# A change to a kernel

A Trainium2 kernel in Tile. Each change is traced through the code before it is run; then its result is given, and at the end why.

## The reference

~~~python
import math
import jax, jax.numpy as jnp
from jax import lax
import numpy as np
D_MODEL = 1024
BATCH = 1
SEQ = 512
DEPTH = 1
CHUNK = 64
D_RNN = 1280
H_RNN = 16
RNN_BLOCK = D_RNN // H_RNN
CONV_A = 4
LRU_C = 8.0
H_ATT = 16
HEAD_DIM = 64
D_ATT = H_ATT * HEAD_DIM
Q_BLOCK = 128
D_FF = 3 * D_MODEL
CONV_F = 3
N_BRANCH = 2
D_IN = 2 * D_RNN + 3 * D_ATT + H_ATT + N_BRANCH * D_MODEL
RMS_EPS = 1e-6
kernel_name = "hybrid_rglru_forgetting_attn_convffn_block"
def rms_norm(x, gain):
    xf = x.astype(jnp.float32)
    y = xf * lax.rsqrt(jnp.mean(xf * xf, axis=-1, keepdims=True) + RMS_EPS)
    return (y * gain.astype(jnp.float32)).astype(x.dtype)
def causal_dwconv(x, w, b):
    k_w, c = w.shape
    y = lax.conv_general_dilated(
        x, w[:, None, :].astype(x.dtype), window_strides=(1,), padding=[(k_w - 1, 0)],
        dimension_numbers=("NWC", "WIO", "NWC"), feature_group_count=c)
    return y + b.astype(x.dtype)
def rg_lru(xc, w_a, b_a, w_x, b_x, lam):
    bsz, s, _ = xc.shape
    xb = xc.reshape(bsz, s, H_RNN, RNN_BLOCK)
    r = jax.nn.sigmoid(jnp.einsum("bshi,hij->bshj", xb, w_a).reshape(bsz, s, D_RNN) + b_a)
    i = jax.nn.sigmoid(jnp.einsum("bshi,hij->bshj", xb, w_x).reshape(bsz, s, D_RNN) + b_x)
    log_a = -LRU_C * r.astype(jnp.float32) * jax.nn.softplus(-lam.astype(jnp.float32))
    a = jnp.exp(log_a)
    b_term = jnp.sqrt(-jnp.expm1(2.0 * log_a)) * (i * xc).astype(jnp.float32)
    def combine(left, right):
        a1, h1 = left
        a2, h2 = right
        return a1 * a2, a2 * h1 + h2
    _, h = lax.associative_scan(combine, (a, b_term), axis=1)
    return h.astype(xc.dtype)
def forgetting_attention(q, k, v, f_logit):
    bsz, s, _ = q.shape
    q = q.reshape(bsz, s, H_ATT, HEAD_DIM).transpose(0, 2, 1, 3)
    k = k.reshape(bsz, s, H_ATT, HEAD_DIM).transpose(0, 2, 1, 3)
    v = v.reshape(bsz, s, H_ATT, HEAD_DIM).transpose(0, 2, 1, 3)
    cum = jnp.cumsum(jax.nn.log_sigmoid(f_logit.astype(jnp.float32)), axis=1).transpose(0, 2, 1)
    scale = 1.0 / math.sqrt(HEAD_DIM)
    outs = []
    for blk in range(s // Q_BLOCK):
        qs, qe = blk * Q_BLOCK, (blk + 1) * Q_BLOCK
        sc = jnp.einsum("bhqd,bhkd->bhqk", q[:, :, qs:qe], k[:, :, :qe]).astype(jnp.float32) * scale
        sc = sc + cum[:, :, qs:qe, None] - cum[:, :, None, :qe]
        allowed = jnp.arange(qe)[None, :] <= jnp.arange(qs, qe)[:, None]
        sc = jnp.where(allowed, sc, -jnp.inf)
        p = jax.nn.softmax(sc, axis=-1).astype(v.dtype)
        outs.append(jnp.einsum("bhqk,bhkd->bhqd", p, v[:, :, :qe]))
    o = jnp.concatenate(outs, axis=2)
    return o.transpose(0, 2, 1, 3).reshape(bsz, s, D_ATT)
def setup_inputs(seed: int = 0) -> dict:
    key = jax.random.key(seed)
    ks = jax.random.split(key, 24)
    f32 = jnp.float32
    nrm = lambda k, shape, fan_in: jax.random.normal(k, shape, f32) * (fan_in ** -0.5)
    gain = lambda k: 1.0 + 0.05 * jax.random.normal(k, (DEPTH, D_MODEL), f32)
    small = lambda k, shape: 0.01 * jax.random.normal(k, shape, f32)
    u = jax.random.uniform(ks[9], (DEPTH, D_RNN), f32, 0.9, 0.999)
    a0 = u ** (1.0 / LRU_C)
    lru_lambda = jnp.log(a0) - jnp.log1p(-a0)
    return {
        "x": jax.random.normal(ks[0], (BATCH, SEQ, D_MODEL), f32),
        "mix_norm_pre": gain(ks[1]),
        "mix_norm_post": gain(ks[2]),
        "w_in": nrm(ks[3], (DEPTH, D_MODEL, D_IN), D_MODEL),
        "conv_a_w": nrm(ks[4], (DEPTH, CONV_A, D_RNN), CONV_A),
        "conv_a_b": small(ks[5], (DEPTH, D_RNN)),
        "w_rg_a": nrm(ks[6], (DEPTH, H_RNN, RNN_BLOCK, RNN_BLOCK), RNN_BLOCK),
        "b_rg_a": small(ks[7], (DEPTH, D_RNN)),
        "w_rg_x": nrm(ks[8], (DEPTH, H_RNN, RNN_BLOCK, RNN_BLOCK), RNN_BLOCK),
        "b_rg_x": small(ks[10], (DEPTH, D_RNN)),
        "lru_lambda": lru_lambda,
        "b_forget": jax.random.uniform(ks[11], (DEPTH, H_ATT), f32, 1.0, 4.0),
        "b_merge": small(ks[12], (DEPTH, N_BRANCH, D_MODEL)),
        "w_proj_a": nrm(ks[13], (DEPTH, D_RNN, D_MODEL), D_RNN),
        "w_proj_b": nrm(ks[14], (DEPTH, D_ATT, D_MODEL), D_ATT),
        "w_out": nrm(ks[15], (DEPTH, D_MODEL, D_MODEL), D_MODEL),
        "ffn_norm_pre": gain(ks[16]),
        "ffn_norm_post": gain(ks[17]),
        "w_up": nrm(ks[18], (DEPTH, D_MODEL, 2 * D_FF), D_MODEL),
        "conv_f_w": nrm(ks[19], (DEPTH, CONV_F, 2 * D_FF), CONV_F),
        "conv_f_b": small(ks[20], (DEPTH, 2 * D_FF)),
        "w_down": nrm(ks[21], (DEPTH, D_FF, D_MODEL), D_FF),
    }
def reference(x, mix_norm_pre, mix_norm_post, w_in, conv_a_w, conv_a_b, w_rg_a, b_rg_a,
              w_rg_x, b_rg_x, lru_lambda, b_forget, b_merge, w_proj_a, w_proj_b, w_out,
              ffn_norm_pre, ffn_norm_post, w_up, conv_f_w, conv_f_b, w_down):
    offs = np.cumsum([D_RNN, D_RNN, D_ATT, D_ATT, D_ATT, H_ATT, D_MODEL]).tolist()
    for layer in range(DEPTH):
        h = rms_norm(x, mix_norm_pre[layer])
        proj = jnp.einsum("bsd,de->bse", h, w_in[layer])
        xa, ga, q, k, v, f_logit, g_a, g_b = jnp.split(proj, offs, axis=-1)
        xc = causal_dwconv(xa, conv_a_w[layer], conv_a_b[layer])
        hr = rg_lru(xc, w_rg_a[layer], b_rg_a[layer], w_rg_x[layer], b_rg_x[layer], lru_lambda[layer])
        y_a = jax.nn.gelu(ga) * hr
        y_b = forgetting_attention(q, k, v, f_logit + b_forget[layer])
        merged = (jax.nn.sigmoid(g_a + b_merge[layer, 0]) * jnp.einsum("bse,ed->bsd", y_a, w_proj_a[layer])
                  + jax.nn.sigmoid(g_b + b_merge[layer, 1]) * jnp.einsum("bse,ed->bsd", y_b, w_proj_b[layer]))
        mix_out = jnp.einsum("bsd,de->bse", merged, w_out[layer])
        x = x + rms_norm(mix_out, mix_norm_post[layer])
        h = rms_norm(x, ffn_norm_pre[layer])
        up = jnp.einsum("bsd,df->bsf", h, w_up[layer])
        up = causal_dwconv(up, conv_f_w[layer], conv_f_b[layer])
        gate, val = jnp.split(up, 2, axis=-1)
        ffn_out = jnp.einsum("bsf,fd->bsd", jax.nn.gelu(gate) * val, w_down[layer])
        x = x + rms_norm(ffn_out, ffn_norm_post[layer])
    return x
_drawn_inputs = setup_inputs
def setup_inputs(seed=0):
    import zlib
    import numpy as np
    out = dict(_drawn_inputs(seed))
    spreads = {}
    factors = {'b_rg_a': 40.017, 'b_rg_x': 24.726, 'b_merge': 8.0, 'conv_f_b': 6.921}
    for name, (base, spread) in spreads.items():
        noise = np.random.default_rng([zlib.crc32(name.encode()), seed]).standard_normal(out[name].shape)
        drawn = base * np.exp(spread * noise) if base else spread * noise
        out[name] = __import__('jax').numpy.asarray(drawn.astype(out[name].dtype))
    for name, factor in factors.items():
        out[name] = (out[name] * factor).astype(out[name].dtype)
    return out
~~~

## The kernel

This version passes the check below. Parts that the changes do not touch are left out, as marked.

~~~python
from contextlib import ExitStack
import concourse.bass as bass
import concourse.tile as tile
from concourse import mybir
from concourse.masks import make_identity
from concourse._compat import with_exitstack
F32 = mybir.dt.float32
F32R = mybir.dt.float32r
BF16 = mybir.dt.bfloat16
AF = mybir.ActivationFunctionType
ALU = mybir.AluOpType
AX = mybir.AxisListType
PSUM = bass.MemoryType.PSUM
P = 128
S = 512
D = 1024
KD = D // P
NT = S // P
DR = 1280
TR = DR // P
# ... lines 21 to 23 left out
H = 16
# ... lines 25 to 27 left out
B_XA, B_GA, B_Q, B_K, B_MA, B_MB, B_V = 0, 10, 20, 28, 36, 44, 52
O_XA, O_GA, O_Q, O_K, O_V, O_F, O_MA, O_MB = 0, 1280, 2560, 3584, 4608, 5632, 5648, 6672
C_CAW, C_CAB, C_BA, C_BX, C_LAM = 0, 40, 50, 60, 70
C_CFW, C_CFB, C_MA, C_MB, C_BF = 80, 224, 272, 280, 288
NC = 289
# ... lines 33 to 43 left out
PO = [0, 128, 384, 768, 1280]
# ... lines 45 to 47 left out
HT = 64
def turns(ap, d=HT):
    if ap.shape[-1] == 2 * d:
        return ap.rearrange("p (a i) -> p i a", a=2)
    return ap.rearrange("p (t a i) -> p t i a", a=2, i=d)
def parted(ap, d=HT):
    if ap.shape[-1] == 2 * d:
        return ap.rearrange("p (i a) -> p a i", a=2)
    return ap.rearrange("p (t i a) -> p t a i", a=2, i=d)
# ... lines 57 to 60 left out
def placed(ap, d=HT):
    if ap.shape[-1] == 2 * d:
        return ap.rearrange("p (a i) -> p a i", a=2)
    return ap.rearrange("p (t a i) -> p t a i", a=2, i=d)
# ... lines 65 to 82 left out
):
    nc = tc.nc
    act, dve, pool, pe = nc.scalar, nc.vector, nc.gpsimd, nc.tensor
    cpool = ctx.enter_context(tc.tile_pool(name="consts", bufs=1))
    wpool = ctx.enter_context(tc.tile_pool(name="weights", bufs=4))
    pstk = ctx.enter_context(ExitStack())
    pspools = [pstk.enter_context(tc.tile_pool(name="psum", bufs=8, space=PSUM, reuse_waits="tile"))]
    small = ctx.enter_context(tc.tile_pool(name="small", bufs=4))
    def bank(name):
        return pspools[-1].tile([P, 512], F32, tag="ps", name=name)
# ... lines 93 to 101 left out
    cpt = cpool.tile([P, NC], F32, name="cpt")
# ... lines 103 to 160 left out
    def rows(w, k):
        return w[k * P : (k + 1) * P, :], (D,)
    order = [(f"xa{t}", *cols(w_in, B_XA + t)) for t in range(TR)]
# ... lines 164 to 234 left out
    def log1p_exp_neg(z, tl):
        y = tl("y")
        dve.scalar_tensor_tensor(out=y, in0=z, scalar=-1.0, in1=z, op0=ALU.mult, op1=ALU.max)
        act.activation(out=y, in_=y, func=AF.Exp, scale=-1.0)
        d = tl("d")
        dve.tensor_scalar(out=d, in0=y, scalar1=2.0, scalar2=None, op0=ALU.add)
        dve.reciprocal(d, d)
        s = tl("s")
        dve.tensor_tensor(out=s, in0=y, in1=d, op=ALU.mult)
        dve.tensor_tensor(out=d, in0=s, in1=s, op=ALU.mult)
        dve.tensor_scalar(out=y, in0=d, scalar1=1.0 / 17.0, scalar2=None, op0=ALU.mult)
        for c in (15, 13, 11, 9, 7, 5, 3):
            dve.scalar_tensor_tensor(out=y, in0=y, scalar=1.0 / c, in1=d, op0=ALU.add, op1=ALU.mult)
        dve.scalar_tensor_tensor(out=s, in0=y, scalar=1.0, in1=s, op0=ALU.add, op1=ALU.mult)
        return s
    mstk = ExitStack()
    gstk = ExitStack()
    hpool = mstk.enter_context(tc.tile_pool(name="hT", bufs=1))
    hh = hpool.tile([P, KD, S], F32R, name="hh")
    hl = hpool.tile([P, KD, S], F32R, name="hl")
    vpools = [mstk.enter_context(tc.tile_pool(name="vy0", bufs=4, reuse_waits="tile"))]
# ... lines 256 to 280 left out
    KH, SH = KD // 2, S // 2
    def sub(out, a, b):
        dve.tensor_tensor(out=out, in0=a, in1=b, op=ALU.subtract)
# ... lines 284 to 292 left out
    class Pair:
# ... lines 294 to 351 left out
        def sums_lo(self, i):
            tl = wpool.tile([P, D], F32R, tag="wl", name=self.name(f"tl{i}"))
# ... lines 354 to 428 left out
    with ExitStack() as rg:
        rt, ixt, tt = {}, {}, {}
        last_act = [None]
        with ExitStack() as r0:
            xpool = r0.enter_context(tc.tile_pool(name="xc", bufs=6, reuse_waits="tile"))
            gwpool = r0.enter_context(tc.tile_pool(name="rgw", bufs=2, reuse_waits="tile"))
# ... lines 435 to 450 left out
            def gate_prep(t):
# ... lines 452 to 461 left out
                tl = None
# ... lines 463 to 466 left out
                else:
                    tl = gwpool.tile([P, S], F32R, tag="halo_l", name=f"halo_l{t}", bufs=1)
# ... lines 469 to 475 left out
            def gate_mm(t):
                n = HROWS[t]
                gh, gl, th, tl = gw.pop(t)
# ... lines 479 to 494 left out
            with tc.tile_pool(name="pre", bufs=2, side="right", reuse_waits="tile") as pre, ExitStack() as wp:
                wpre = wp.enter_context(tc.tile_pool(name="wpre", bufs=2, side="right", reuse_waits="tile"))
# ... lines 497 to 517 left out
                ones = xpool.tile([P, S], F32R, tag="xc", name="ones")
# ... lines 519 to 537 left out
                def scaled(t, g):
                    c = HALVES[g]
                    dve.scalar_tensor_tensor(out=xns[t][:, c], in0=xts[t][:, c], scalar=rss[t], in1=pgain[g],
                                             op0=ALU.mult, op1=ALU.mult)
                def turn(t, g):
                    ptr[t, g] = turn_block(xns[t], t, g, "p")
                def evac_hi(t, g):
                    lasts[0] = turned_hi(ptr[t, g], t, g, hh)
                def evac_lo(t, g):
                    lasts[1] = turned_lo(ptr[t, g], t, g, hh, hl)
                def half(i, c):
                    project_half(pss[i], us[i].parts(), hh, hl, c)
                def by_kind(i, c, kinds):
                    wh, wl = us[i].parts()
                    for n, (w, h, k0, k1) in enumerate(kinds):
                        for k in range(k0, k1):
                            pe.matmul(pss[i][:, c], (wh, wl)[w][:, k], turns((hh, hl)[h][:, k, c]),
# ... lines 555 to 563 left out
                for c in HALVES:
                    pool.tensor_tensor(out=us[0].wl[:, c], in0=us[0].raw[:, c], in1=us[0].wh[:, c].bitcast(F32),
                                       op=ALU.subtract)
# ... lines 567 to 598 left out
                for t in (2, 3):
                    project(pss[t], us[t].parts(), hh, hl)
                man.close()
                for i in lasts:
                    after.enter_context(tc.issue_after(i.ins))
                lm = pre.tile([P, TR], F32, name="lm", bufs=1)
                lam = cpt[:, C_LAM : C_LAM + TR]
                l1p = log1p_exp_neg(lam, lambda n: pre.tile([P, TR], F32, name=f"lp_{n}_sp", bufs=1))
                dve.tensor_scalar(out=lm, in0=lam, scalar1=-1.0, scalar2=0.0, op0=ALU.mult, op1=ALU.max)
                dve.scalar_tensor_tensor(out=lm, in0=l1p, scalar=2.0, in1=lm, op0=ALU.mult, op1=ALU.add)
                dve.tensor_scalar(out=sp4, in0=lm, scalar1=4.0, scalar2=None, op0=ALU.mult)
                dve.tensor_scalar(out=sp8, in0=lm, scalar1=-8.0, scalar2=None, op0=ALU.mult)
                dve.tensor_scalar(out=hb, in0=cpt[:, C_MA : C_MA + 2 * KD], scalar1=0.5, scalar2=None, op0=ALU.mult)
# ... lines 612 to 621 left out
            rpool = rg.enter_context(tc.tile_pool(name="rgate", bufs=TR, side="right", reuse_waits="tile"))
            for t in range(NF, TR + NF):
                u = unit(order[t][0])
                if t - 3 < TR:
                    gate_prep(t - 3)
                if t < TR:
                    ps = bank(f"xa{t}")
                    project(ps, u, hh, hl)
# ... lines 630 to 637 left out
                if t < TR:
                    conv_a(t, ps)
                    next(ga)
                    split_a(t)
                else:
                    next(ga)
                next(ga, None)
        after.close()
        vpools.append(mstk.enter_context(tc.tile_pool(name="vy1", bufs=4, reuse_waits="tile")))
        rg2 = rg.enter_context(ExitStack())
        tpool = rg2.enter_context(tc.tile_pool(name="rtanh", bufs=TR, side="right", reuse_waits="tile"))
        gpool = rg2.enter_context(tc.tile_pool(name="gelu", bufs=2, side="right", reuse_waits="tile"))
        def batch(ops):
            with tc.issue_after(last_act[0].ins):
                for op in ops:
                    last_act[0] = op()
        def rg_tanh(t):
            tt[t] = tpool.tile([P, S], F32, tag="tt", name=f"tt{t}")
            return lambda: act.activation(out=tt[t], in_=rt[t], func=AF.Tanh, scale=sp4[:, t : t + 1])
        def rg_exp(t):
            return lambda: act.activation(out=rt[t], in_=rt[t], func=AF.Exp, scale=sp8[:, t : t + 1])
        def rg_sqrt(t):
            return lambda: act.activation(out=tt[t], in_=tt[t], func=AF.Sqrt)
        def inflow(t):
            dve.scalar_tensor_tensor(out=ixt[t], in0=rt[t], scalar=1.0, in1=ixt[t], op0=ALU.add, op1=ALU.mult)
        def scan(t):
            dve.tensor_tensor(out=tt[t], in0=tt[t], in1=ixt[t], op=ALU.mult)
            dve.tensor_tensor_scan(out=ixt[t], data0=rt[t], data1=tt[t], initial=0.0, op0=ALU.mult, op1=ALU.add)
        gas, yh, yl = {}, {}, {}
        def gate_out(t):
            gl = gpool.tile([P, S], F32, tag="gelu", name=f"gelu{t}")
            batch([lambda: act.activation(out=gl, in_=gas[t], func=AF.Gelu_apprx_tanh)])
            dve.tensor_tensor(out=gl, in0=gl, in1=ixt[t], op=ALU.mult)
            yh[t] = rpool.tile([P, S], F32R, tag="r", name=f"yh{t}")
            yl[t] = rpool.tile([P, S], F32R, tag="ix", name=f"yl{t}")
# ... lines 673 to 688 stand in the diff
            gas[t] = bank(f"ga{t}")
            w = unit(f"ga{t}")
            project(gas[t], w, hh, hl)
            background(2, w)
            sq, sc = steps.get(t, ((), ()))
            batch([rg_sqrt(i) for i in sq])
            for i in sc:
                scan(i)
            for i in outs.get(t, ()):
# ... lines 698 to 732 stand in the diff
        gates = Halved("g", lambda e: w_in[(B_MA if e[:2] == "ma" else B_MB) + int(e[2])], hh, hl)
        GP = [(f"{w}{e}", f"{w}{e + 1}") for w in ("ma", "mb") for e in range(0, 8, 2)]
        gp = {}
        dstk = mstk.enter_context(ExitStack())
# ... lines 737 to 762 stand in the diff
                gp[0].sums_hi(0)
                gp[0].sums_lo(0)
            elif step == 15:
                gp[0].sums_hi(1)
                gp[0].sums_lo(1)
        pps = {}
        for step, (e, half) in enumerate(PA_ORDER):
            if half == 0:
                pps[e] = bank(f"pa{e}")
            wh, wl = unit(f"pa{e}_{half}", min(2, len(PA_ORDER) - step))
            for i in range(5):
                k = 5 * half + i
                mm3(pps[e], wh[:, i], wl[:, i], turns(yh[k], SH), turns(yl[k], SH), k == 0, k == TR - 1)
            background(1, (wh, wl))
            if half == 1:
                act.copy(pa[:, e], pps[e])
            early_sums(step)
# ... lines 780 to 784 left out
    def gate_use(name, tg):
        e = int(name[2])
        if name[:2] == "ma":
            dve.scalar_tensor_tensor(out=pa[:, e], in0=tg, scalar=1.0, in1=pa[:, e], op0=ALU.add, op1=ALU.mult)
        else:
            nc.sync.dma_start(gmb[e], tg)
    def held(name, ahead):
        ps = bank(name)
        project(ps, unit(name, ahead), hh, hl)
        return ps
    def gate_epilogue(b, which, step):
        if b and step < 2:
            name = b.tiles[which == "c"]
            if step == 0:
# ... lines 799 to 802 left out
    def prep_alloc(p):
        bias = []
        for h in (2 * p, 2 * p + 1):
            B = bpool.tile([P, PO[NT]], F32, tag="B", name=f"B{h}")
            nc.gpsimd.dma_start(B, cnd[h : h + 1, :].partition_broadcast(P))
            bias.append(B)
        for B in bias:
            for b in (3, 2, 1, 0):
                diag = B[:, PO[b + 1] - P : PO[b + 1]]
# ... lines 812 to 814 left out
    with ExitStack() as g2:
        spool = g2.enter_context(tc.tile_pool(name="gsums", bufs=1, side="right", reuse_waits="tile"))
        gates.sh = [spool.tile([P, KH, SH], F32R, name=f"gsh{i}") for i in range(4)]
        gates.sl = [spool.tile([P, KH, SH], F32R, name=f"gsl{i}") for i in range(4)]
        gp[1] = Pair(gates, 1, GP[1])
        man = g2.enter_context(ExitStack())
        man.enter_context(tc.manual_schedule())
        for i, f in enumerate((fq[3], fq[0], fq[2], fq[1])):
            act.copy(gates.sh[i], f)
            sub(gates.sl[i], f, gates.sh[i].bitcast(F32))
        hfstk.close()
        st0pool = splitstk.enter_context(tc.tile_pool(name="gsplit0", bufs=2, side="right", reuse_waits="tile"))
        st1pool = splitstk.enter_context(tc.tile_pool(name="gsplit1", bufs=2, side="right", reuse_waits="tile"))
        gates.stpools = [st0pool, st1pool]
        gates.subtract = True
        none = Nothing()
        p, n = gp[0], gp[1]
# ... lines 832 to 846 left out
        gp[2] = Pair(gates, 2, GP[2])
        def more(j):
            if j + 3 < len(GP):
                gp[j + 3] = Pair(gates, j + 3, GP[j + 3])
            elif j + 2 < len(GP):
                pass
            elif j + 2 == len(GP):
                fetch(where["q1"])
        for j in range(len(GP)):
            period(gp[j], gp.get(j - 1), gp.get(j + 1, none), gp.get(j + 2, none), gate_epilogue, lambda: more(j))
            gp.pop(j - 1, None)
        splitstk.close()
        sumstk.close()
        bpool = bstk.enter_context(tc.tile_pool(name="bias", bufs=2, reuse_waits="tile"))
        bias = prep_alloc(0)
        b = gp.pop(len(GP) - 1)
# ... lines 863 to 867 left out
    with ExitStack() as at:
        at.enter_context(bstk)
        apool = at.enter_context(tc.tile_pool(name="attn", bufs=2, reuse_waits="tile"))
        def halves(ps, name):
            hi = apool.tile([P, S], F32R, tag=f"{name[0]}h", name=f"h_{name}", bufs=1)
            lo = apool.tile([P, S], F32R, tag=f"{name[0]}l", name=f"l_{name}", bufs=1)
            rounded.append(act.copy(by_fours(hi), fours(ps)))
            dve.tensor_tensor(out=by_fours(lo), in0=fours(ps), in1=by_fours(hi.bitcast(F32)), op=ALU.subtract)
            return hi, lo
        def scores(p, q, k, bias):
            regs = []
            for h in (2 * p, 2 * p + 1):
                b02, b1, b3 = bank(f"s{h}a"), bank(f"s{h}b"), bank(f"s{h}c")
                regs.append([b02[:, 0:128], b1[:, 0:256], b02[:, 128:512], b3])
            for b in (3, 2, 1, 0):
                w = P * (b + 1)
                for i, (l, r) in enumerate(((0, 0), (0, 1), (1, 0))):
                    for j in range(2):
                        c = slice(HD * j, HD * (j + 1))
                        pe.matmul(regs[j][b], q[l][c, b * P : w], turns(k[r][c, 0:w]), start=i == 0, stop=i == 2)
            res = []
            for j in range(2):
                h = 2 * p + j
                Pt = apool.tile([P, PO[NT]], F32, tag="P", name=f"P{h}", bufs=4)
                mx = small.tile([P, NT], F32, tag="mx", name=f"mx{h}")
                sm = small.tile([P, NT], F32, tag="sm", name=f"sm{h}")
# ... lines 894 to 902 left out
                res.append((Pt, sm))
            return res
        def normalise(pts):
            for Pt, sm in pts:
                dve.reciprocal(sm, sm)
                for b in (3, 2, 0, 1):
                    w = P * (b + 1)
                    dve.tensor_scalar(out=Pt[:, PO[b] : PO[b] + w], in0=Pt[:, PO[b] : PO[b] + w],
                                      scalar1=sm[:, b : b + 1], scalar2=None, op0=ALU.mult)
        def pt(p, pts):
            blocks = [PO[b] + kb * P for kb in (0, 1, 3, 2) for b in range(kb, NT)]
            tbs = [[bank(f"pt{2 * p + j}_{half}") for half in range(2)] for j in range(2)]
            rest = [bank(f"pt{2 * p}_r{half}") for half in range(2)]
# ... lines 916 to 922 left out
            for j in range(2):
                h = 2 * p + j
                th = apool.tile([P, PO[NT]], F32R, tag="PTh", name=f"PTh{h}")
                tl = apool.tile([P, PO[NT]], F32R, tag="PTl", name=f"PTl{h}")
                thv, tlv = (a.rearrange("p (i h c) -> p i h c", h=2, c=HD) for a in (th, tl))
                for i0, i1, src, o in ((0, 8, tbs[j], 0), (8, 10, rest, P * j)):
                    for half in range(2):
                        ps = src[half][:, o : o + (i1 - i0) * HD].rearrange("p (i c) -> p i c", c=HD)
                        copied[p] = act.copy(thv[:, i0:i1, half], ps)
                        dve.tensor_tensor(out=tlv[:, i0:i1, half], in0=ps, in1=thv[:, i0:i1, half].bitcast(F32), op=ALU.subtract)
                res.append((th, tl))
            return res
        def av(p, pts):
            y = apool.tile([P, S], F32, tag="y", name=f"y{p}", bufs=2)
            tmp = apool.tile([P, S], F32, tag="ytmp", name=f"ytmp{p}", bufs=1)
            for j in range(2):
                th, tl = pts[j]
                po = bank(f"av{2 * p + j}")
                for kb in range(NT):
                    st = vt[p][:, kb, 2 * j : 2 * j + 2, :].rearrange("p a b -> p (a b)")
                    d = slice(PTO[kb], PTO[kb] + S - kb * P)
                    pe.matmul(po[:, kb * P :], st, turns(th[:, d]), start=kb == 0, stop=False)
                    pe.matmul(po[:, kb * P :], st, turns(tl[:, d]), start=False, stop=kb == NT - 1)
                r = slice(HD * j, HD * (j + 1))
                o = slice(HD * (1 - j), HD * (2 - j))
                act.copy(tmp[r], po[o])
                dve.tensor_tensor(out=y[r], in0=po[r], in1=tmp[r], op=ALU.add)
            yb[p] = vpools[p // 4].tile([P, 2, S], F32R, tag="vy", name=f"yb{p}")
            act.copy(yb[p][:, 0], y)
            dve.tensor_tensor(out=yb[p][:, 1], in0=y, in1=yb[p][:, 0].bitcast(F32), op=ALU.subtract)
        pb, pbw = {}, {}
        def pb_part(e, ks):
            if e not in pb:
                pb[e] = bank(f"pb{e}")
                with ExitStack() as held_back:
                    if e == 2:
                        held_back.enter_context(tc.issue_after(copied[KD - 2].ins))
                    pbw[e] = unit(f"pb{e}", 1)
            wh, wl = pbw[e]
            for k in ks:
                mm3(pb[e], wh[:, k], wl[:, k], turns(yb[k][:, 0]), turns(yb[k][:, 1]), k == 0, k == KD - 1)
        rounded, copied = [], {}
        def behind(name, ahead=2):
            with tc.issue_after(rounded[-1].ins):
# ... lines 967 to 969 left out
        for p in range(KD):
# ... lines 971 to 975 left out
            if 0 < p < KD - 1:
                pq = bank(f"q{p + 1}")
                project(pq, (unit if p > 1 else behind)(f"q{p + 1}"), hh, hl)
            elif p:
# ... lines 980 to 982 left out
            if p < KD - 1:
                pk = bank(f"k{p + 1}")
                project(pk, behind(f"k{p + 1}", 2 if p else 0), hh, hl)
# ... lines 986 to 1000 left out
        for e in range(2):
            for w in pbw[e]:
                pe.matmul(pb[e], w[:, i], turns(yb[i][:, 0]), start=False, stop=False)
        for e in range(2):
            pe.matmul(pb[e], pbw[e][0][:, i], turns(yb[i][:, 1]), start=False, stop=False)
        pb_part(2, range(KD - 1))
        av(KD - 1, pts)
    ustk = ExitStack()
    h2pool = ustk.enter_context(tc.tile_pool(name="h2T", bufs=1, side="right", reuse_waits="tile"))
    h2h = h2pool.tile([P, KD, S], F32R, name="h2h")
    h2l = h2pool.tile([P, KD, S], F32R, name="h2l")
    mgpool = gstk.enter_context(tc.tile_pool(name="merged", bufs=1, side="right", reuse_waits="tile"))
# ... lines 1013 to 1019 left out
    dstk.close()
    for e in range(2):
        tg_load(e)
    for e in range(KD):
        tg_load(e + 2)
        pb_part(e, range(KD - 1 if e < 3 else 0, KD))
        tg = tgs[e]
        dve.scalar_tensor_tensor(out=tg, in0=tg, scalar=1.0, in1=pb[e], op0=ALU.add, op1=ALU.mult)
        pool.tensor_tensor(out=tg, in0=tg, in1=pa[:, e], op=ALU.add)
        act.copy(placed(mh[:, e]), parted(tg))
        dve.tensor_tensor(out=placed(ml[:, e]), in0=parted(tg), in1=placed(mh[:, e].bitcast(F32)), op=ALU.subtract)
    mstk.close()
    fstk = ctx.enter_context(ExitStack())
# ... lines 1033 to 1038 stand in the diff
            for hf in halves:
                c = slice(512 * hf, 512 * hf + 512)
                dst = acc[t][hf]
                pe.matmul(dst, ah[:, tok], turns(wh[:, c], SH), start=k == 0, stop=False)
                pe.matmul(dst, ah[:, tok], turns(wl[:, c], SH), start=False, stop=False)
                pe.matmul(dst, al[:, tok], turns(wh[:, c], SH), start=False, stop=k == nk - 1)
    ups = Halved("", lambda e: w_up[int(e[2:])], h2h, h2l)
    def up_pair(j):
        return Pair(ups, j, (f"up{j}", f"up{j + JF}"))
    turned, scaled2 = {}, {}
    with ExitStack() as mix:
        wfpools = [mix.enter_context(tc.tile_pool(name="wfirst0", bufs=1, reuse_waits="tile"))]
        wfpools.append(mix.enter_context(tc.tile_pool(name="wfirst1", bufs=1, reuse_waits="tile")))
        npool = mix.enter_context(tc.tile_pool(name="norm", bufs=2, reuse_waits="tile"))
        special["up0"], special[f"up{JF}"] = wfpools
        hf = npool.tile([P, KD, S], F32, name="hf", bufs=1)
        gb = [npool.tile([P, D], F32, name=f"gain{i}", bufs=1) for i in range(2)]
        nstk = ExitStack()
        n2pool = nstk.enter_context(tc.tile_pool(name="norm2", bufs=2, reuse_waits="tile"))
        for i in range(2):
            nc.sync.dma_start(gb[i], gains[i + 1 : i + 2, :].partition_broadcast(P))
        def mix_norm(t, acc):
            u = n2pool.tile([P, D], F32, tag="u", name=f"u{t}")
            xn = n2pool.tile([P, D], F32, tag="xn", name=f"xn2_{t}")
            s2 = small.tile([P, 2], F32, tag="s2", name=f"s2_mix{t}")
            for i, c in enumerate(HALVES):
                act.activation(out=xn[:, c], in_=acc[t][i], func=AF.Square, accum_out=s2[:, i : i + 1])
                dve.tensor_tensor(out=u[:, c], in0=acc[t][i], in1=gb[0][:, c], op=ALU.mult)
            yield
            ss = small.tile([P, 1], F32, tag="ss", name=f"ss_mix{t}")
            dve.tensor_tensor(out=ss, in0=s2[:, 0:1], in1=s2[:, 1:2], op=ALU.add)
            rs = rstd_of(ss, f"mix{t}", eps4)
            if t > 1:
                yield
            s3 = small.tile([P, 2], F32, tag="s2", name=f"s2_f{t}")
            for i, c in enumerate(HALVES):
# ... lines 1075 to 1080 stand in the diff
            rs = rstd_of(ss, f"f{t}")
            for c in HALVES:
                scaled2[t] = dve.scalar_tensor_tensor(out=xn[:, c], in0=x2t[:, t, c], scalar=rs, in1=gb[1][:, c],
                                                      op0=ALU.mult, op1=ALU.mult)
            yield
            turned[t] = to_channels(xn, t, h2h, h2l, hf, "f")
        def out_phase(ph, acc, steps):
            late = []
            for k in range(KD):
# ... lines 1090 to 1092 left out
                else:
                    late.append((k, mh[:, k], ml[:, k], wh, wl))
                for g in steps.get(k, ()):
                    next(g, None)
# ... lines 1097 to 1099 left out
        acc = [{t: [bank(f"wo{t}_{i}") for i in range(2)] for t in (0, 1)}]
        out_phase(0, acc[0], {})
        acc.append({t: [bank(f"wo{t}_{i}") for i in range(2)] for t in (2, 3)})
        g0, g1 = mix_norm(0, acc[0]), mix_norm(1, acc[0])
        next(g0)
        next(g1)
        out_phase(1, acc[1], {0: (g0, g1), 1: (g0, g1), 3: (g0,), 4: (g1,)})
        gstk.close()
        spool = ustk.enter_context(tc.tile_pool(name="sums", bufs=1, side="right", reuse_waits="tile"))
# ... lines 1109 to 1111 left out
        ups.tpool = ustk.enter_context(tc.tile_pool(name="tsum", bufs=3, side="right", reuse_waits="tile"))
        def token_sums(t):
# ... lines 1114 to 1117 left out
            dve.tensor_tensor(out=f21, in0=f11, in1=f21, op=ALU.subtract)
            dve.tensor_tensor(out=f11, in0=f22, in1=f11, op=ALU.subtract)
            dve.tensor_tensor(out=f12, in0=f12, in1=f11, op=ALU.subtract)
            yield
            for i, f in enumerate((f22, f11, f21, f12)):
                act.copy(sh[i][:, :, c1], f)
                dve.tensor_tensor(out=sl[i][:, :, c1], in0=f, in1=sh[i][:, :, c1].bitcast(F32), op=ALU.subtract)
        first = []
        def first_half(e, ready_only=False):
            first.append((bank(f"up{e}"), unit(f"up{e}", 0)))
            project_half(*first[-1], h2h, h2l, X)
        g2, g3 = mix_norm(2, acc[1]), mix_norm(3, acc[1])
        next(g2)
        next(g3)
# ... lines 1132 to 1134 left out
        for _ in range(2):
            next(g2)
            next(g3)
        first_half(1)
        next(g2)
        fetch(where[f"up{1 + JF}"], scaled2[2])
        next(g3)
        next(g2, None)
        fetch(where["up2"])
        first_half(1 + JF)
        next(g3, None)
# ... lines 1146 to 1149 left out
        next(s2)
        first_half(2 + JF)
        nstk.close()
        st1pool = ustk.enter_context(tc.tile_pool(name="strassen1", bufs=2, side="right", reuse_waits="tile"))
        ups.stpools = [ustk.enter_context(tc.tile_pool(name="strassen", bufs=2, side="right", reuse_waits="tile")), st1pool]
        with ExitStack() as later:
            for i in turned[NT - 1]:
                later.enter_context(tc.issue_after(i.ins))
# ... lines 1158 to 1161 left out
        with tc.manual_schedule():
            next(s2, None)
# ... lines 1164 to 1166 left out
            next(s3)
# ... lines 1168 to 1171 left out
            next(s3, None)
    ypool = fstk.enter_context(tc.tile_pool(name="ff", bufs=3, reuse_waits="tile"))
    ydram = ctx.enter_context(tc.tile_pool(name="ffd", bufs=1, space=bass.MemoryType.DRAM))
    yd = [ydram.tile([P, 2, S], F32, name=f"yd{j}") for j in range(JF // 2)]
    upool = ustk.enter_context(tc.tile_pool(name="up", bufs=3, reuse_waits="tile"))
# ... lines 1177 to 1181 left out
    def taps(e, ps, c):
        for j in (1, 0):
            s = 2 - j
            dve.scalar_tensor_tensor(out=c[:, s:], in0=ps[:, : S - s], scalar=col(C_CFW + 3 * e + j),
                                     in1=c[:, s:], op0=ALU.mult, op1=ALU.add)
    def gelu(g):
        last_act[0] = act.activation(out=g, in_=g, func=AF.Gelu_apprx_tanh)
    def glu(j, g, v):
        y = ypool.tile([P, S], F32, tag="yf", name=f"yf{j}", bufs=2)
        (dve if j == JF - 1 else pool).tensor_tensor(out=y, in0=g, in1=v, op=ALU.mult)
        (nc.gpsimd if j == JF - 1 else nc.sync).dma_start(yd[j // 2][:, j % 2], y)
    def up_epilogue(b, which, step):
        if which == "a" and step > 1 and not b:
            if step == 3:
# ... lines 1196 to 1198 left out
        elif b and step == 0:
# ... lines 1200 to 1202 left out
        elif b and step == 1:
            e, ps = (b.j, b.a) if which == "a" else (b.j + JF, b.c)
            taps(e, ps, b.u[which])
        elif b and step == 2:
            gelu(b.u["a"])
        elif b:
# ... lines 1209 to 1218 left out
    man2 = ExitStack()
# ... lines 1220 to 1248 left out
    m.sums(0)
    PRODUCTS = (1, 4, 5, 6, 7, 3, 2)
    WQ = {1: (0, 0), 2: (1, 0), 3: (1, 1), 4: 3, 5: 0, 6: 1, 7: 2}
    STEPS = [(n, m) for n in PRODUCTS for m in range(NS)]
    wd, yraw, yhl, dpools, LATE = {}, {}, {}, [], 4
    def load_w(i):
        if i < len(STEPS):
            n, m = STEPS[i]
            wd[i] = Split(td[WQ[n]][m] if n > 3 else down_block(*WQ[n], m), (2, DH), f"dn{n}_{m}")
# ... lines 1258 to 1272 stand in the diff
            y_hi(i)
            wd[i].lo(dve)
            y_lo(i)
    slot, kept = {}, {}
    def down_step(i, ts=(0, 1), c=None):
        n, m = STEPS[i]
        fresh = n in (1, 2, 4, 5)
        if m == 0 and fresh and ts[0] == 0:
            slot[n] = [bank(f"dn{n}_{t}") for t in range(2)]
            if n == 2:
                slot[n][1] = [slot[n][1], bank("dn2_2")]
        dst = slot[{6: 1, 7: 1, 3: 5}.get(n, n)]
        wh, wl = wd[i].parts()
        ah, al = yhl[i][:2]
        for t in ts:
# ... lines 1288 to 1291 left out
            for d, x in outs:
                h = slice(x.start // 2, x.stop // 2)
                for k in range(2):
                    first, last = fresh and m == k == 0, m == NS - 1 and k == 1
                    bh, bl = turns(wh[:, k], SH)[:, h], turns(wl[:, k], SH)[:, h]
# ... lines 1297 to 1300 left out
    def load(j):
        if NU < j < JF - 3:
            pairs[j + 3] = up_pair(j + 3)
        elif j == JF - 2:
# ... lines 1305 to 1307 left out
    with man2:
# ... lines 1309 to 1358 left out
        ustk.close()
        dpool = fstk.enter_context(tc.tile_pool(name="down", bufs=1, reuse_waits="tile"))
        dpools.append(dpool)
# ... lines 1362 to 1365 left out
        def minus(out, a, b):
            dve.scalar_tensor_tensor(out=out, in0=a, scalar=-1.0, in1=b, op0=ALU.mult, op1=ALU.subtract)
# ... lines 1368 to 1371 left out
        def s1(m):
            sub(q[1, 0, m], q[1, 1, m], q[1, 0, m])
# ... lines 1374 to 1383 left out
        def hold(i, ps):
            kept[i] = [dpool.tile([P, DH], F32, name=f"kept{i}_{t}") for t in range(2)]
            for t in range(2):
                act.copy(kept[i][t], ps[t])
        def fold(i, t, ps):
            dve.tensor_tensor(out=kept[i][t], in0=ps, in1=kept[i][t], op=ALU.add)
        s2o = {t: small.tile([P, 3], F32, name=f"s2_o{t}", bufs=1) for t in range(NT)}
        os = [dpool.tile([P, D], F32, name=f"o{t}") for t in range(NT)]
# ... lines 1392 to 1394 left out
        def gained(t, h, src):
            dve.tensor_tensor(out=os[t][:, HALVES[h]], in0=src, in1=gpost[:, HALVES[h]], op=ALU.mult)
        rso = {}
        def scale_of(t, third=None):
            ss = small.tile([P, 1], F32, tag="ss", name=f"ss_o{t}")
            dve.tensor_scalar(out=ss, in0=s2o[t][:, 0:1], scalar1=s2o[t][:, 1:2], scalar2=third, op0=ALU.add,
                              **({} if third is None else {"op1": ALU.add}))
            rso[t] = rstd_of(ss, f"o{t}")
        def finish(t, c, queue):
            dve.scalar_tensor_tensor(out=os[t][:, c], in0=os[t][:, c], scalar=rso[t], in1=x2t[:, t, c],
                                     op0=ALU.mult, op1=ALU.add)
# ... lines 1406 to 1412 stand in the diff
        gpost = dpool.tile([P, D], F32, name="gpost")
        for m in range(3):
            load_22(m)
        load_w(7)
        for m in range(NS):
            for i, f, a in ((1, load_22, (m,)), (6, load_q, (1, 0, m)), (12, load_q, (0, 0, m)), (19, load_12, (m,)),
                            (8, s1, (m,)), (14, s2, (m,)), (20, s3, (m,)), (26, s4, (m,))):
                if f is not load_22 or m > 2:
                    extra[i + m].append(lambda f=f, a=a: f(*a))
# ... lines 1422 to 1427 stand in the diff
        extra[at_[7] - 1].append(lambda: hold(6, slot[1]))
        for t in range(2):
            todo = []
            for h, n in ((1, 5), (0, 4)):
                todo += [lambda t=t, n=n: fold(n, t, slot[1][t]),
                         lambda t=t, h=h, n=n: (square(2 + t, h, kept[n][t]), gained(2 + t, h, kept[n][t]))]
            todo.append(lambda t=t: (scale_of(2 + t), finish_by_dma(2 + t, (nc.gpsimd, nc.sync)[t])))
            for i, f in enumerate(todo):
                extra[at_[3] + 4 * t + i].append(f)
        for t in range(2):
            a = at_[2] + 2 + t
            extra[a].append(lambda t=t: fold(6, t, slot[5][t]))
            extra[a].append(lambda t=t: (square(t, 1, kept[6][t]), gained(t, 1, kept[6][t])))
        for i in range(3, len(STEPS)):
# ... lines 1442 to 1444 left out
            if i < len(STEPS) - LATE:
                prep(i + 2)
                for f in extra[i]:
# ... lines 1448 to 1450 left out
        for i in range(len(STEPS) - LATE, len(STEPS)):
            for f in extra[i]:
# ... lines 1453 to 1462 left out
        def gained_part(t, c):
            dve.tensor_tensor(out=os[t][:, c], in0=kept[1][t][:, c], in1=gpost[:, c], op=ALU.mult)
# ... lines 1465 to 1477 left out
_INS = ["x", "gains", "cp", "w_in", "w_f", "rgw", "w_proj_a", "w_proj_b", "w_out", "w_up", "w_down"]
_OUTS = [((S, D), "float32")]
def _lay_out(ins):
    import numpy as np
    f = lambda n: np.asarray(ins[n])[0]
    cp = np.zeros((P, NC), np.float32)
    tiles = lambda v: v.reshape(-1, P).T
    cp[:, C_CAW:C_CAB] = f("conv_a_w").T.reshape(TR, P, 4).transpose(1, 0, 2).reshape(P, -1)
# ... lines 1486 to 1489 left out
    cp[:, C_CFW:C_CFB] = f("conv_f_w").T.reshape(2 * JF, P, 3).transpose(1, 0, 2).reshape(P, -1)
    cp[:, C_CFB:C_MA] = tiles(f("conv_f_b"))
    cp[:, C_MA:C_MB] = tiles(f("b_merge")[0])
    cp[:, C_MB:C_BF] = tiles(f("b_merge")[1])
    cp[:H, C_BF] = f("b_forget")
    rg = np.zeros((P, TR, 4, P), np.float32)
    for g, name in enumerate(("w_rg_a", "w_rg_x")):
        w = f(name)
        def block_rows(r0, r1, t, dst):
            for b in range(H):
# ... lines 1500 to 1512 left out
    def spread(w):
        return w.reshape(w.shape[0], -1, HB, 2).transpose(0, 1, 3, 2).reshape(w.shape)
    HB = 256
    r = {"x": f("x").reshape(NT, HT, 2, D).transpose(0, 2, 1, 3).reshape(S, D), "w_out": spread(f("w_out"))}
    def blocks(w, rows, cols):
        a = w.reshape(-1, rows // P, P, w.shape[1] // cols, cols).transpose(3, 0, 2, 1, 4)
        return a.reshape(-1, P, rows // P * cols)
    w = f("w_in")
    at = lambda o, n: w[:, o : o + n]
    tiled = [blocks(at(o, n), D, P) for o, n in ((O_XA, DR), (O_GA, DR), (O_Q, D), (O_K, D), (O_MA, D), (O_MB, D))]
    r["w_in"] = np.concatenate(tiled + [blocks(spread(at(O_V, D)), 2 * P, 512)])
    r["w_f"] = blocks(at(O_F, H), D, H)[0]
    r["w_proj_a"] = blocks(f("w_proj_a"), DR // 2, P)
    r["w_proj_b"] = blocks(f("w_proj_b"), D, P)
    r["w_up"] = blocks(f("w_up"), D, P)
    down = spread(f("w_down")).reshape(2, DF // 2, D)
    r["w_down"] = np.concatenate([blocks(d[:, c : c + D // 2], 2 * P, D // 2) for d in down for c in (0, D // 2)])
    r.update(gains=gains, cp=cp, rgw=rg)
    return r
def kernel(**inputs):
# ... lines 1533 to 1537 left out
    laid = _lay_out(inputs)
    nc = _bacc.Bacc("TRN2", target_bir_lowering=False, num_devices=1)
    arrays, args = {}, []
    for name in _INS:
        a = _np.ascontiguousarray(laid[name])
        arrays[f"in_{name}_dram"] = a
        args.append(nc.dram_tensor(f"in_{name}_dram", a.shape, _mybir.dt.from_np(a.dtype), kind="ExternalInput").ap())
    for i, (shape, dtype) in enumerate(_OUTS):
        dt = _mybir.dt.from_np(_np.dtype(dtype))
        args.append(nc.dram_tensor(f"out_{i}_dram", shape, dt, kind="ExternalOutput").ap())
# ... lines 1548 to 1552 stand in the diff
~~~

## The check

Each version is built for the chip and then run in the instruction-level simulator with its race detector on. The run must end, and the outputs must be finite and agree with the reference within bounds. A version can fail by a data race, a semaphore race, a deadlock, NaN or inf, wrong values, a read of memory that it has not written, or a refusal by the build. The simulator fills memory that was never written with NaN and refuses most reads of bytes that still belong to an earlier tile. Tile gives a tile its slot at its first write; tiles of one tag take their slots in the order in which the code first writes them, while other ready work may be reordered; a deadlock over slots is found when the kernel is built. The race detector takes semaphore waits and drains, with what follows from them, as order. Queue order serves between TensorE's matmuls and transposes, except in the row-tile case below; on another engine it does not order a compute instruction's write after an earlier compute instruction's read, whatever the distance. It also counts as data races, when nothing orders them, two engines on one PSUM bank and 32-partition quadrant, reads included; two matmuls from different row tiles of one tiling mode into one bank and quadrant; and two Pool instructions in which different Q7 cores both read or both write the same 16 partitions, the cores being counted from each operand's start partition. A wait on an engine's compute instruction covers its earlier compute instructions. Most reads of SBUF or PSUM bytes last written under another tensor's name are refused, padding included.

## Change 1, to the kernel above

~~~diff
--- before.py
+++ after.py
@@ -673,16 +673,55 @@
             act.copy(placed(yh[t], SH), parted(gl, SH))
             dve.tensor_tensor(out=placed(yl[t], SH), in0=parted(gl, SH), in1=placed(yh[t].bitcast(F32), SH),
                               op=ALU.subtract)
+        cnd = ctx.enter_context(tc.tile_pool(name="cnd", bufs=1, space=bass.MemoryType.DRAM)).tile([H, PO[NT]], F32, name="cnd")
+        def forget():
+            def tl(name, n=H, dt=F32):
+                return fpool.tile([P, S], dt, name=f"f_{name}")[0:n]
+            fr = tl("fr", P)[:, : KD * H].rearrange("p (k e) -> p k e", k=KD)
+            nc.sync.dma_start(fr, w_f)
+            fw = tl("fw", P, F32R)[:, : KD * 48].rearrange("p (k e) -> p k e", k=KD)
+            pool.memset(fw[:, :, H:32].bitcast(F32), 0.0)
+            act.copy(fw[:, :, 0:H], fr)
+            dve.tensor_tensor(out=fw[:, :, 32:48], in0=fr, in1=fw[:, :, 0:H].bitcast(F32), op=ALU.subtract)
+            yield
+            pf = bank("f")
+            for k in range(KD):
+                pe.matmul(pf[0:48], fw[:, k], turns(hh[:, k]), start=k == 0, stop=False)
+                pe.matmul(pf[0:48], fw[:, k], turns(hl[:, k]), start=False, stop=k == KD - 1)
+            z = tl("z")
+            yield
+            act.copy(z, pf[32:48])
+            dve.scalar_tensor_tensor(out=z, in0=pf[0:H], scalar=cpt[0:H, C_BF : C_BF + 1], in1=z, op0=ALU.add, op1=ALU.add)
+            with tc.issue_after(last_act[0].ins):
+                l1p = log1p_exp_neg(z, tl)
+            yield
+            dve.tensor_scalar(out=z, in0=z, scalar1=0.0, scalar2=None, op0=ALU.min)
+            dve.scalar_tensor_tensor(out=z, in0=l1p, scalar=-2.0, in1=z, op0=ALU.mult, op1=ALU.add)
+            ones = tl("ones")
+            pool.memset(ones, 1.0)
+            cum = tl("cum")
+            dve.tensor_tensor_scan(out=cum, data0=ones, data1=z, initial=0.0, op0=ALU.mult, op1=ALU.add)
+            keys = tl("keys")
+            dve.tensor_scalar(out=placed(keys), in0=parted(cum), scalar1=-8.0, scalar2=None, op0=ALU.mult)
+            for b in range(NT):
+                nc.sync.dma_start(cnd[:, PO[b] : PO[b + 1]], keys[:, : PO[b + 1] - PO[b]])
         v_out(0, pv)
         pv = v_start(1)
+        fstk0 = rg2.enter_context(ExitStack())
+        fpool = fstk0.enter_context(tc.tile_pool(name="forget", bufs=1, side="right", reuse_waits="tile"))
+        fg = forget()
         for u in range(4):
             w = unit(f"v1_{u}")
+            if u != 1:
+                next(fg, None)
             v_mm(u, pv, w)
             background(1, w)
             for t in range(5 * u // 2, 5 * (u + 1) // 2):
                 batch([rg_tanh(t), rg_exp(t)])
                 inflow(t)
+        next(fg, None)
         v_out(1, pv)
+        fstk0.close()
         steps = {0: (range(0, 4), ()), 1: (range(4, TR), range(0, 2)), 2: ((), range(2, 5)), 3: ((), range(5, 7)), 4: ((), range(7, 9)), 5: ((), range(9, TR))}
         outs = {2: (0,), 3: (1,), 4: (2, 3), 5: (4,), 6: (5,), 7: (6, 7), 8: (8,), 9: (9,)}
         for t in range(TR):
@@ -698,35 +737,6 @@
                 gate_out(i)
         papool = mstk.enter_context(tc.tile_pool(name="pa", bufs=1, reuse_waits="tile"))
         pa = papool.tile([P, KD, S], F32, name="pa")
-        cnd = ctx.enter_context(tc.tile_pool(name="cnd", bufs=1, space=bass.MemoryType.DRAM)).tile([H, PO[NT]], F32, name="cnd")
-        def forget():
-            def tl(name, n=H, dt=F32):
-                return tpool.tile([P, S], dt, tag="tt", name=f"f_{name}")[0:n]
-            fr = tl("fr", P)[:, : KD * H].rearrange("p (k e) -> p k e", k=KD)
-            nc.sync.dma_start(fr, w_f)
-            fw = tl("fw", P, F32R)[:, : KD * 48].rearrange("p (k e) -> p k e", k=KD)
-            pool.memset(fw[:, :, H:32].bitcast(F32), 0.0)
-            act.copy(fw[:, :, 0:H], fr)
-            dve.tensor_tensor(out=fw[:, :, 32:48], in0=fr, in1=fw[:, :, 0:H].bitcast(F32), op=ALU.subtract)
-            pf = bank("f")
-            for k in range(KD):
-                pe.matmul(pf[0:48], fw[:, k], turns(hh[:, k]), start=k == 0, stop=False)
-                pe.matmul(pf[0:48], fw[:, k], turns(hl[:, k]), start=False, stop=k == KD - 1)
-            z = tl("z")
-            act.copy(z, pf[32:48])
-            dve.scalar_tensor_tensor(out=z, in0=pf[0:H], scalar=cpt[0:H, C_BF : C_BF + 1], in1=z, op0=ALU.add, op1=ALU.add)
-            with tc.issue_after(last_act[0].ins):
-                l1p = log1p_exp_neg(z, tl)
-            dve.tensor_scalar(out=z, in0=z, scalar1=0.0, scalar2=None, op0=ALU.min)
-            dve.scalar_tensor_tensor(out=z, in0=l1p, scalar=-2.0, in1=z, op0=ALU.mult, op1=ALU.add)
-            ones = tl("ones")
-            pool.memset(ones, 1.0)
-            cum = tl("cum")
-            dve.tensor_tensor_scan(out=cum, data0=ones, data1=z, initial=0.0, op0=ALU.mult, op1=ALU.add)
-            keys = tl("keys")
-            dve.tensor_scalar(out=placed(keys), in0=parted(cum), scalar1=-8.0, scalar2=None, op0=ALU.mult)
-            for b in range(NT):
-                nc.sync.dma_start(cnd[:, PO[b] : PO[b + 1]], keys[:, : PO[b + 1] - PO[b]])
         tgpool = mstk.enter_context(tc.tile_pool(name="tg", bufs=3, reuse_waits="tile"))
         gdram = ctx.enter_context(tc.tile_pool(name="gdram", bufs=1, space=bass.MemoryType.DRAM))
         gmb = [gdram.tile([P, S], F32, name=f"gmb{e}") for e in range(KD)]
@@ -737,26 +747,25 @@
         sumstk, hfstk, splitstk, bstk = (ExitStack() for _ in range(4))
         fq = []
         def early_sums(step):
-            if step == 3:
-                forget()
+            if step == 0:
                 rg2.close()
                 gates.kpool = dstk.enter_context(tc.tile_pool(name="gkeep", bufs=2, reuse_waits="tile"))
                 gates.tpool = sumstk.enter_context(tc.tile_pool(name="gsum", bufs=2, reuse_waits="tile"))
                 hfpool = hfstk.enter_context(tc.tile_pool(name="hf", bufs=1, reuse_waits="tile"))
                 fq.extend(hfpool.tile([P, KH, SH], F32, name=f"hf{i}") for i in range(4))
-            elif 6 <= step < 10:
-                i = step - 6
+            elif step < 5:
+                i = step - 1
                 k, c = (slice(0, KH), slice(KH, KD))[i % 2], (X, Y)[i // 2]
                 dve.tensor_tensor(out=fq[i], in0=hh[:, k, c].bitcast(F32), in1=hl[:, k, c].bitcast(F32), op=ALU.add)
-            elif step == 10:
+            elif step == 5:
                 dve.tensor_tensor(out=fq[3], in0=fq[2], in1=fq[3], op=ALU.add)
                 sub(fq[2], fq[0], fq[2])
-            elif step == 11:
+            elif step == 6:
                 sub(fq[0], fq[3], fq[0])
                 sub(fq[1], fq[1], fq[0])
+            elif step == 11:
+                gp[0] = Pair(gates, 0, GP[0])
             elif step == 12:
-                gp[0] = Pair(gates, 0, GP[0])
-            elif step == 13:
                 gp[0].sums(0)
                 gp[0].sums(1)
             elif step == 14:
@@ -1033,6 +1042,13 @@
     xpool = fstk.enter_context(tc.tile_pool(name="x2", bufs=1, reuse_waits="tile"))
     x2t = xpool.tile([P, NT, D], F32, name="x2t")
     nc.sync.dma_start(x2t, xv)
+    x2d = ctx.enter_context(tc.tile_pool(name="x2d", bufs=1, space=bass.MemoryType.DRAM)).tile([S, D], F32, name="x2d")
+    x2n = x2d.rearrange("(t i a) d -> t a i d", a=2, i=HT)
+    def x2_out(t):
+        for a in range(2):
+            act.dma_start(x2n[t, a], x2t[HT * a : HT * (a + 1), t])
+    def x2_back(t):
+        nc.sync.dma_start(x2t[:, t], x2d[t * P : (t + 1) * P])
     def out_matmuls(acc, toks, k, ah, al, wh, wl, nk, halves=(0, 1)):
         for t in toks:
             tok = slice(t * P, (t + 1) * P)
@@ -1075,6 +1091,7 @@
                 dve.scalar_tensor_tensor(out=x2t[:, t, c], in0=u[:, c], scalar=rs, in1=x2t[:, t, c],
                                          op0=ALU.mult, op1=ALU.add)
                 act.activation(out=xn[:, c], in_=x2t[:, t, c], func=AF.Square, accum_out=s3[:, i : i + 1])
+            x2_out(t)
             yield
             ss = small.tile([P, 1], F32, tag="ss", name=f"ss_f{t}")
             dve.tensor_tensor(out=ss, in0=s3[:, 0:1], in1=s3[:, 1:2], op=ALU.add)
@@ -1258,15 +1275,13 @@
     def load_first(m):
         yraw[1, m] = ypool.tile([P, 2, SH], F32, tag="yr", name=f"yr{m}")
         nc.sync.dma_start(yraw[1, m], yd[m][:, :, X])
-    def tokens(y, order):
-        return order(y.rearrange("p k c -> p (k c)"))
     def y_hi(i):
         pl, b = (ypool, 3) if i < NS else (dpools[0], LATE)
         yhl[i] = [pl.tile([P, 2, SH], F32R, tag=f"a{x}", name=f"a{x}{i}", bufs=b) for x in "hl"]
         yhl[i].append(yraw[STEPS[i]])
-        act.copy(tokens(yhl[i][0], placed), tokens(yhl[i][2], parted))
+        act.copy(yhl[i][0], yhl[i][2])
     def y_lo(i):
-        sub(tokens(yhl[i][1], placed), tokens(yhl[i][2], parted), tokens(yhl[i][0].bitcast(F32), placed))
+        sub(yhl[i][1], yhl[i][2], yhl[i][0].bitcast(F32))
     def prep(i):
         if i < len(STEPS):
             wd[i].hi()
@@ -1406,7 +1421,7 @@
             queue.dma_start(ov[:, t, c], os[t][:, c])
         def finish_by_dma(t, queue):
             act.activation(out=os[t], in_=os[t], func=AF.Copy, scale=rso[t])
-            nc.gpsimd.dma_start(os[t], x2t[:, t], accum_op=ALU.add)
+            nc.gpsimd.dma_start(os[t], x2d[t * P : (t + 1) * P], accum_op=ALU.add)
             queue.dma_start(ov[:, t], os[t])
         extra = {i: [] for i in range(len(STEPS))}
         at_ = {n: NS * PRODUCTS.index(n) for n in PRODUCTS}
@@ -1422,6 +1437,8 @@
         extra[5].append(lambda: nc.sync.dma_start(gpost, gains[3:4, :].partition_broadcast(P)))
         extra[9].append(lambda: act.mul(gpost[:, DH:], gpost[:, DH:], -1.0))
         extra[9].append(lambda: act.activation(out=warm, in_=epst, func=AF.Sqrt))
+        for t in range(2):
+            extra[18 + 9 * t].append(lambda t=t: x2_back(t))
         extra[at_[4]].append(lambda: hold(1, slot[1]))
         extra[at_[5]].append(lambda: hold(4, slot[4]))
         extra[at_[6]].append(lambda: hold(5, slot[5]))
@@ -1548,5 +1565,4 @@
     with _tile.TileContext(nc) as tc:
         kernel_body(tc, *args)
     r = _run(nc, [arrays], core_ids=[0])
-    rows = r.results[0]["out_0_dram"].reshape(NT, 2, HT, D)
-    return rows.transpose(0, 2, 1, 3).reshape(1, S, D)
+    return r.results[0]["out_0_dram"][None]
~~~

### Trace

1. Hunks in the diff's order.
 - `cnd` (DRAM) and `forget()` move ahead of `v_out(0, pv)`. `forget` becomes a generator with three `yield`s. Its tiles come from `fpool` (bufs=1, right side, own names) instead of `tpool` tag "tt".
 - The v1 loop calls `next(fg, None)` at u = 0, 2, 3 and once after. `fstk0.close()` follows `v_out(1, pv)`.
 - The old `forget` is removed. `early_sums` steps shift: 3→0, 6..9→1..4, 10→5, 11→6, 12→11, 13→12.
 - New DRAM tile `x2d` [S, D], view `x2n`, and helpers `x2_out` (ACT queue) and `x2_back` (SP queue).
 - `mix_norm` calls `x2_out(t)` before a `yield`.
 - `y_hi`/`y_lo` drop the `placed`/`parted` reordering.
 - `finish_by_dma` adds from `x2d` instead of `x2t`.
 - `x2_back` runs in `extra[18]` and `extra[27]`.
 - The host returns the rows unpermuted.

2. Generator trips. u=0: load of `fr`, memset, split into `fw`, first yield. u=1: skipped. u=2: 16 matmuls into `pf`, then `z = tl("z")`, second yield. u=3: `z` written, `l1p` computed, third yield. After the loop: `ones`, `cum`, `keys` and four DMAs into `cnd`, then the end, taken by the `None` default. All four parts run, so `cnd` is written in full: `PO[b+1]-PO[b]` is 128, 256, 384, 512, summing to 1280.

3. Are the names in `fpool` separate slots? `log1p_exp_neg` holds `y`, `d`, `s` live together. The earlier passing call uses `pre.tile([P, TR], F32, name=f"lp_{n}_sp", bufs=1)` in the same untagged form inside a lambda, and it could not work with one shared slot. The nine names fr, fw, z, y, d, s, ones, cum, keys are each allocated once, so no slot is awaited.

4. Is there space? `fpool` is 9 × 2048 = 18432 bytes. With `tpool` (20480) and `gelu` (4096) it makes 43008. Before the change, `pa` (8×512×4 = 16384) and `tg` (3×2048 = 6144) were open beside `tpool` and `gelu`: 47104. The pools beneath are the same. `pa` and `tg` open after `fstk0.close()`, so the peak with `fpool` open is lower than one that already fitted. `fpool` is opened last on the right and closed first, which keeps stack order.

5. PSUM: does `bank("f")` create a cycle? It is first written at u=2, after v1's banks were started at u=0. The slot it may need belongs to v0's banks, freed by `v_out(0, pv)`, which depends on nothing in v1. `bank("ga0")` comes later. Readers of `pf` are `act.copy(z, pf[32:48])` and the DVE instruction on `pf[0:H]`. The latter reads `z`, so it waits for the ACT copy. The group starts with `start=k == 0`, ends at k=7, and holds the bank alone.

6. Does `forget` read anything not yet written? The moving operands are `hh` and `hl`, complete since the xa projections. `fw` columns 0:16, 16:32 and 32:48 come from ACT, Pool and DVE respectively, covering the 48 that are read. `last_act[0]` at u=3 holds an `rg_exp` from u=2's batch, so `.ins` exists. That block adds an edge only backwards in time, to an `rg_exp` that waits for nothing of `forget`, so it closes no loop here. The Pool memsets start at partition 0, so each Q7 core keeps its own 16 partitions.

7. Does closing `rg2` at step 0 strand a reader? `tt` and `gelu` are last used by `gate_out`, whose final call is `outs[9]` in the ga loop, before the PA loop. `yh`/`yl` sit in `rpool`, entered on `rg`, still open. The sums run i = 0..3 at steps 1..4, then the combinations at 5 and 6, in the former order. `fq` is filled at step 0. The new chain has no overlap: 0, 1–4, 5, 6, 11, 12, 14, 15.

8. `Pair(gates, 0, GP[0])` now comes one PA step earlier. Could its fetches take weight slots that the remaining PA units need? Both the constructor and `unit` are left out, so this stays a residual risk. The printed `min(2, len(PA_ORDER) - step)` shows the prefetch depth unchanged.

9. Token order of `x2d`. The host puts token t·128+2i+a at row t·128+64a+i, so `x2t[64a+i, t]` holds that token. `x2n[t, a]` selects rows t·128+2i+a, shape [64, 1024], matching `x2t[HT*a : HT*(a+1), t]`. So `x2d` is in natural order. t = 0..3 with a = 0, 1 writes all 512 rows.

10. Token order of the down output. `glu` stores `y` in natural order: the old code read it through `parted` "(t i a)", and the conv taps shift along it. Old `placed` turned it into (a i). Now `yhl` stays natural, so PSUM row p of block t is token t·128+p. The Strassen halves are 256 tokens, whole blocks, so combining X and Y is unaffected. Norm factors are per row. Shapes: `yhl` is [P, 2, SH], and `yraw` passed "p k c" before, so it is 3-D too. A leftover use of `tokens` in an omitted line cannot be excluded, though every printed use is gone.

11. Residual rows. t = 2, 3: `finish_by_dma` adds `x2d[t*P : (t+1)*P]`, natural. It stays on GpSimd, where the Trainium skill's DMA page places accumulate, and DRAM is a valid source. t = 0, 1: `finish` reads `x2t[:, t, c]`, which needs `x2_back` first. NS = 1536/256 = 6, so there are 42 steps; `at_[2]` is 36. Extras 18 and 27 lie in the range 3..37 and run before those rows are finished. The host's `[None]` gives (1, 512, 1024) in natural order, consistent with the rest.

12. Ordering of the `x2d` traffic. Could `x2_back` overwrite `x2t` while Square, `scaled2` or the `x2_out` DMA still reads it? Could it read `x2d` before both stores land? The skill says queues do not order DMAs; the completion semaphore does. Both buffers are pool tiles, so each access is recorded and waits are generated, as for `yd` and `cnd`. The view `x2n` is a rearrangement of the same tile. For its data, `x2_out` waits only for the DVE writes of `x2t[:, t]`, already in front of it in code. Even inside the manually ordered part, `x2_back` depends only on earlier work.

13. Yield counts. `x2_out` adds no `yield`, so the `next(g…)` calls advance as before, and `turned[t]` is set at the same call.

14. Weighing. Placement, banks, space and the row permutation all close on printed lines. The riskiest new access is `x2_back(t)` overwriting `x2t` with rows stored through `x2n`. It closes on the tile dependencies and on `x2n`'s "(t i a)" split, which matches the natural rows of `yhl`. The unseen constructor in step 8 and the omitted down lines hold the remaining doubt. The version is expected to pass.

Verdict before the run: it passes the check (chance of passing: 84 in 100).

### Result

The version passed the check. It also gave the right result on a Trainium2 chip.

## Why change 1 passed

A near version produced NaN or inf:

~~~text
NonfiniteError: cnd_1216 has 163840 nan elements, 100%
~~~

From that version to this one:

~~~diff
--- before.py
+++ after.py
@@ -720,4 +720,5 @@
                 batch([rg_tanh(t), rg_exp(t)])
                 inflow(t)
+        next(fg, None)
         v_out(1, pv)
         fstk0.close()
~~~

The easiest place to break is the new generator `forget()`. It has three `yield`s, so its body runs in four parts. The loop `for u in range(4)` guarded by `if u != 1` resumes it only at u = 0, 2 and 3. That reaches the third `yield`, just after `l1p = log1p_exp_neg(z, tl)`. The scan, `keys` and the four `nc.sync.dma_start(cnd[:, PO[b] : PO[b + 1]], ...)` belong to the fourth part. The line `next(fg, None)` after the loop runs that part, before `fstk0.close()` ends the pool of its tiles.

The near version lacks exactly that line. No instruction that writes `cnd` is ever traced, and Python reports nothing about a generator left suspended. The first printed reader is `nc.gpsimd.dma_start(B, cnd[h : h + 1, :].partition_broadcast(P))`. One row of 1280 read for 128 partitions is 163840 elements, the count in the message, and all of them are NaN. The read is thus likely this broadcast.

The deciding rule comes from the check: memory never written holds NaN. That four resumptions are needed comes from the code. In this version the four DMAs cover 128 + 256 + 384 + 512 = 1280 columns of all 16 rows. The near version on a chip: not run.

The trace in hindsight. The forecast was right. Step 2 decided it: it counted four parts against three resumptions in the loop and one after, then summed the `cnd` columns to 1280. One sentence of step 7 is false: `gate_out` does not read `tt`. The last use of `tt` is in `scan`, whose final call is at t = 5 of the ga loop. That is still before the PA loop, so the conclusion of the step stands. Steps 5 and 8 rested on left-out lines (the bodies of `v_out` and `v_start`, and the `Pair` constructor with `unit`), and step 10 on omitted lines of the down phase. The pass settles those doubts for the simulator. The correct result on the chip settles the row order of `x2d`, `yhl` and the host's return for the run made.

To carry over. When a helper is turned into a generator and interleaved with a loop, count its `yield`s against every `next` that really executes, skipped trips included. The part after the last `yield` needs one more resumption, before its pool closes and before its output is read.
